# A change to a kernel

A Trainium2 kernel in raw Bass. Each change is traced through the code before it is run; then its result is given, and at the end why.

## The inputs

From the reference program:

~~~python
D_MODEL = 1024
BATCH = 1
SEQ = 512
DEPTH = 1
POOL_WINDOWS = (2, 4, 8, 16)
POOL_GROUPS = 4
POOL_GROUP_DIM = 128
POOL_WIDTH = POOL_GROUPS * POOL_GROUP_DIM
ATTN_HEADS = 8
ATTN_HEAD_DIM = 128
ATTN_WIDTH = ATTN_HEADS * ATTN_HEAD_DIM
KV_DIM = ATTN_HEAD_DIM
IDX_HEADS = 4
IDX_DIM = 64
TOPK_MAX = 256
Q_BLOCK = 128
N_BUCKETS = 32
MAX_DISTANCE = 128
N_MEM = 256
MEM_HEADS = 4
MEM_HEAD_DIM = 128
MEM_WIDTH = MEM_HEADS * MEM_HEAD_DIM
D_FF = -(-8 * D_MODEL // (3 * 256)) * 256
EPS = 1e-6
IN_SPLITS = (POOL_WIDTH, ATTN_WIDTH, KV_DIM, KV_DIM, IDX_HEADS * IDX_DIM, IDX_DIM, IDX_HEADS, D_MODEL, D_MODEL)
IN_WIDTH = sum(IN_SPLITS)
DEPTH_2 = 2
HEAD_DIM = 64
ATTN_WIDTH_2 = D_MODEL
N_Q_HEADS = ATTN_WIDTH_2 // HEAD_DIM
N_KV_HEADS = N_Q_HEADS // 4
Q_PER_KV = N_Q_HEADS // N_KV_HEADS
KV_WIDTH = N_KV_HEADS * HEAD_DIM
WINDOW = 128
ATTN_BLOCK = 128
D_INNER = D_MODEL
SSM_HEAD_DIM = 64
N_SSM_HEADS = D_INNER // SSM_HEAD_DIM
N_SSM_GROUPS = 2
D_STATE = 128
def setup_inputs(seed=0):
    out = dict(first_inputs(seed))
    for name, value in second_inputs(seed + 1).items():
        if name != "x":
            out[name + "_2"] = value
    return out
def setup_inputs(seed=0):
    import zlib
    import numpy as np
    out = dict(_drawn_inputs(seed))
    spreads = {}
    factors = {'norm_mix_post': 3.158,
     'pool_scale': 2.955,
     'norm_mem_pre': 3.69,
     'norm_mem_post': 3.562,
     'norm_ffn_pre': 3.335,
     'norm_ffn_post': 4.828,
     'conv_b_2': 7.653,
     'd_skip_2': 3.964,
     'ssm_norm_w_2': 24.552,
     'sinks_2': 4.912}
    for name, (base, spread) in spreads.items():
        noise = np.random.default_rng([zlib.crc32(name.encode()), seed]).standard_normal(out[name].shape)
        drawn = base * np.exp(spread * noise) if base else spread * noise
        out[name] = __import__('jax').numpy.asarray(drawn.astype(out[name].dtype))
    for name, factor in factors.items():
        out[name] = (out[name] * factor).astype(out[name].dtype)
    return out
~~~

## The kernel

This version passes the check below. Parts that the changes do not touch are left out, as marked.

~~~python
from contextlib import ExitStack
import numpy as np
import concourse.bass as bass
from concourse import mybir
F32 = mybir.dt.float32
F32R = mybir.dt.float32r
I32 = mybir.dt.int32
ALU = mybir.AluOpType
ACT = mybir.ActivationFunctionType
AX = mybir.AxisListType.X
P = 128
T = 512
NT = T // P
D = 1024
KD = D // P
BLOCKS = 8
RING = 4
KB = 1024
EPS1 = 1e-6
EPS2 = 1e-5
NEG = -1e30
TAKEN = -3e38
TOPK = 128
ALPHA = 4.0 ** 0.25
POOL_WINDOWS = (2, 4, 8, 16)
D_FF = 2816
KF = D_FF // P
NM = 256
WARM = 4
C_ID, C_ONE, C_CAUS, C_TRIL, C_DIST, C_HOT, C_INV, C_SLOPE = 0, 128, 256, 384, 512, 896, 1280, 1344
C_N = 1360
(Q_MIXPRE, Q_MIXPOST, Q_MEMPRE, Q_MEMKV, Q_MEMPOST, Q_FFNPRE, Q_FFNPOST, Q_PSCALE, Q_TAB) = \
    (0, 8, 16, 24, 32, 40, 48, 56, 60)
Q_N = 68
L_CW, L_CB, L_SKIP, L_NORM, L_LNG, L_LNB, L_SINK, L_DTB, L_ALOG, L_N = 0, 48, 60, 68, 76, 84, 92, 108, 109, 110
class Signal:
    def __init__(self, sem, step=1):
        self.sem, self.step, self.n, self.at = sem, step, 0, {}
    def add(self, *key):
        self.n += self.step
        assert self.at.setdefault(key, self.n) == self.n, key
        return self.sem, self.step
    def __call__(self, *key):
        return self.sem, self.at.get(key, 1)
class Counting:
    def nothing(self, *a, **k):
        return self
    matmul = transpose = activation = tensor_tensor = tensor_scalar = scalar_tensor_tensor = nothing
    tensor_copy = tensor_reduce = tensor_tensor_scan = reciprocal = max = match_replace = memset = nothing
    dma_start = wait_ge = then_inc = nothing
DMA_SIGNALS = ("par", "con", "lpar", "mem", "strip", "stored_rows", *(f"x{k}" for k in range(KD)),
# ... lines 52 to 58 stand in the diff
    "lo", "summed", "scaled", "step", "indexed", "chosen", "masked", "evened", "moved", "gated", "updated",
    "convolved", "decay", "chunked", "merged",
)
class Memory:
    def __init__(self, nc, ctx, ins, out):
        base = (nc.sbuf_base + 63) // 64 * 64
        def at(name, kb, shape, dt=F32):
            size = 4 * int(np.prod(shape[1:]))
            assert base + kb * KB + size <= nc.sbuf_top, (name, kb, size)
            return nc.alloc_sbuf_tensor_at(name, shape, dt, offset=base + int(kb * KB))
        self.ins, self.out = ins, out
        self.bank, self.unit = {}, {}
        self.X = at("X", 0, [P, KD, T])
        self.RAW = at("RAW", 16, [P, RING, BLOCKS * P])
        self.WH = at("WH", 32, [P, RING, BLOCKS * P], F32R)
        self.WL = at("WL", 48, [P, RING, BLOCKS * P], F32R)
        self.AH = at("AH", 64, [P, KD, T], F32R)
        self.AL = at("AL", 80, [P, KD, T], F32R)
        self.SUMS = at("SUMS", 111.5 + 92.5, [P, T])
        self.SQ = at("SQ", 96, [P, 2, T])
        self.RSTD = at("RSTD", 100, [P, 2, T])
        self.CON = at("CON", 104, [P, C_N])
        self.PAR = at("PAR", 109.375, [P, Q_N])
        self.LPARS = at("LPARS", 109.75, [P, 2, L_N])
        self.SINKB = at("SINKB", 110.6875, [P, 2, 16])
        self.ST = at("ST", 111.125, [P, 64])
        self.ONES = at("ONES", 111.375, [P, 8])
        Z = 111.5
        self.IDENT = self.CON[:, C_ID:C_ID + P]
        self.ONEC = self.CON[:, C_ONE:C_ONE + 1]
        self.psum = [ctx.enter_context(nc.psum_tensor(f"bank{b}", [P, T], F32)) for b in range(8)]
        self.kT = at("kT", Z + 0, [P, T])
        self.vTM = at("vTM", Z + 2, [P, NT, P])
        self.MSK = at("MSK", Z + 4, [P, 1280])
        self.STRIP = at("STRIP", Z + 9, [P, 8, 256])
# ... lines 94 to 156 left out
def over(t, n, w):
    return t.unsqueeze(2).to_broadcast([P, n, w])
# ... lines 159 to 162 left out
def sync_program(e, m, s, n_units):
    for u in range(n_units):
# ... lines 165 to 167 left out
        if u < RING:
            for k in ((1,), (2, 3), (4, 5), (6, 7))[u]:
                e.dma_start(m.X[:, k, :], m.ins["x"][:, k, :]).then_inc(*s[f"x{k}"].add())
# ... lines 171 to 173 left out
    for k in range(KD):
        e.wait_ge(*s["copied"]("ln", 1, k))
        e.dma_start(m.out[:, k, :], m.X[:, k, :]).then_inc(*s["stored"].add(k))
    e.wait_ge(*s["stored"](KD - 1))
def gpsimd_program(e, m, s, n_units):
    e.memset(m.UP[:, 0, 0:T], 0.0).then_inc(*s["zeros"].add())
    e.memset(m.ONES[:, :], 1.0).then_inc(*s["ones"].add())
    e.wait_ge(*s["rowed"]())
    e.dma_start(m.ins["scratch"], m.ROW[0:8, :].unsqueeze(1).to_broadcast([8, P, 384])).then_inc(*s["stored_rows"].add())
    for u in range(m.unit.get(("mixed", 3), 0) + 2, m.unit.get(("a", KD - 1), 0) + 1 + 1):
        e.wait_ge(*s["unit_hi"](u))
        e.tensor_tensor(m.WL[:, u % RING, :], m.RAW[:, u % RING, :], m.WH[:, u % RING, :].bitcast(F32), ALU.subtract).then_inc(
            *s["unit_low"].add(u))
    e.wait_ge(*s["stored_rows"]())
    e.dma_start(m.STRIP[:, :, :], m.ins["scratch"].rearrange("h p c -> h (p c)")[:, 127:127 + P * 383]
                .rearrange("h (p c) -> p h c", c=383)[:, :, 0:256]).then_inc(*s["strip"].add())
    for L in range(2):
        e.wait_ge(*s["decay"](L))
        e.dma_start(m.ins["decays"][L], m.acF[0:16, :]).then_inc(*s["rates"].add(L))
        e.wait_ge(*s["rates"](L))
        def decays(c, g):
            if c or g:
                e.wait_ge(*s["exped"]("decays", L, c if g else c - 1, 1 - g))
            e.dma_start(m.A[:, :, :], m.ins["decays"][L, 8 * g:8 * g + 8, c * P:(c + 1) * P].partition_broadcast(P)).then_inc(
                *s["rates_spread"].add(L, c, g))
        def weights(c, t):
            e.wait_ge(*s["moved"]("winweight", L, c, t))
            e.dma_start(m.ins["weights"][L, c, t].rearrange("h q p -> (h q) p"), m.WROW[t][:, :]).then_inc(
                *s["weights"].add(L, c, t))
            e.wait_ge(*s["weights"](L, c, t))
            if c:
                e.wait_ge(*s["evened"]("win", L, c - 1, t))
            elif t:
                e.wait_ge(*s["turned"]("dt", L))
            for hh in range(2):
                i = e.dma_start(m.WSP[t][64 * hh:64 * hh + 64, :],
                                m.ins["weights"][L, c, t, hh].rearrange("q p -> (q p)").partition_broadcast(64))
                i.then_inc(*s["weights_spread"].add(L, c, t, hh))
        decays(0, 0)
        for c in range(NT):
            decays(c, 1)
            weights(c, 0)
# ... lines 216 to 221 stand in the diff
    place = {"block": 0, "tile": 0}
    A_hi, A_lo = (lambda k: m.AH[:, k, :]), (lambda k: m.AL[:, k, :])
    def free(b):
        if b in emptied:
            e.wait_ge(*emptied[b])
    def product(o, hi, lo, nk, key, ks=None, cols=P, more=False, need=None, parts="hl"):
        for k in ks or range(nk):
            u, b = divmod(place["block"], BLOCKS)
            if b == 0 and "h" in parts:
                e.wait_ge(*split(m, s, u))
            if need:
                need(k)
            wh, wl = (t[:, u % RING, b * P:b * P + cols] for t in (m.WH, m.WL))
            if "h" in parts:
                w = e.matmul(o, wh, hi(k), start=k == 0, stop=False, skip_group_check=True)
                if b == 0 and u:
                    w.then_inc(*s["unit_read"].add(u - 1))
                w = e.matmul(o, wl, hi(k), start=False, stop=False, skip_group_check=True)
            if "l" in parts:
                w = e.matmul(o, wh, lo(k), start=False, stop=k == nk - 1, skip_group_check=True)
                if k == nk - 1:
                    w.then_inc(*s["tile"].add(*key))
                    m.unit[key] = u
            done = b == BLOCKS - 1 or (k == nk - 1 and not more)
            place["block"] = (u + 1) * BLOCKS if done else place["block"] + 1
    def next_bank():
        place["tile"] += 1
        return place["tile"] % 2
    def dense(hi, lo, nk, key, reader, n=T, **how):
        b = m.bank[key] = next_bank()
        free(b)
        product(psum[b][0:how.get("cols", P), 0:n], hi, lo, nk, key, **how)
        emptied[b] = s[reader](*key)
    def group(hi, lo, nk, keys, reader, stage, between=None, before=None):
        m.bank.update((key, 2 + i) for i, key in enumerate(keys))
        for k in range(nk):
# ... lines 258 to 261 left out
            for i, key in enumerate(keys):
                if k == 0:
                    free(2 + i)
# ... lines 265 to 271 left out
        for i, key in enumerate(keys):
            emptied[2 + i] = s[reader](*key)
    def mm(o, l, r, start, stop):
        return e.matmul(o, l, r, start=start, stop=stop, skip_group_check=True)
    def turn(o, a):
        k = a.shape[0]
        return e.transpose(o, a, m.IDENT[0:k, 0:k])
    def keep_at_work(n):
        free(5)
        for i in range(n):
            mm(psum[5][:, 0:256], m.IDENT, m.CON[:, 0:256], True, True)
    def total(key, n=KD, nt=NT):
        e.wait_ge(*s["summed"](key, n - 2))
        free(7)
        for q in range(nt):
            mm(psum[7][:, q:q + 1], m.SUMS[:, q * P:(q + 1) * P], m.ONEC, q == 0, False)
        e.wait_ge(*s["squared"](key, n - 1))
        for q in range(nt):
            w = mm(psum[7][:, q:q + 1], m.SQ[:, (n - 1) % 2, q * P:(q + 1) * P], m.ONEC, False, True)
        w.then_inc(*s["total"].add(key))
        emptied[7] = s["step"](key, "v")
    def spread(key, slot, c=None, nt=NT):
        c = 36 + 8 * slot if c is None else c
        e.wait_ge(*s["step"](key, "root"))
        free(6)
        for q in range(nt):
            w = mm(psum[6][:, q * P:(q + 1) * P], m.ST[:, c + q:c + q + 1].to_broadcast([P, P]), m.IDENT, q == 0, True)
        w.then_inc(*s["spread"].add(key))
        emptied[6] = s["updated"]("x", key, KD - 1) if key in ("out", "memout", "down") else s["rstd"](key)
    def shifted_total(L, k):
        e.wait_ge(*s["updated"]("z", L, k))
        first = k == KD - 2
        if first:
            free(6)
        for q in range(NT):
            w = mm(psum[6][:, q:q + 1], m.X[:, k, q * P:(q + 1) * P], m.ONEC, first and q == 0, not first)
        if first:
            e.wait_ge(*s["summed"](("ln", L), k))
            free(7)
            src = m.SUMS
        else:
            w.then_inc(*s["total"].add("rest", L))
            emptied[6] = s["step"](("ln", L), "rest")
            e.wait_ge(*s["squared"](("ln", L), k))
            src = m.SQ[:, k % 2, :]
        for q in range(NT):
            w = mm(psum[7][:, q:q + 1], src[:, q * P:(q + 1) * P], m.ONEC, first and q == 0, not first)
# ... lines 319 to 332 stand in the diff
    def mix_total():
        e.wait_ge(*s["con"]())
        total("mix")
    group(A_hi, A_lo, KD, [("ki",), ("qi", 0), ("qi", 1), ("k",)], "scaled", ("mix",), between=mix_total)
    dense(A_hi, A_lo, KD, ("v",), "scaled")
    spread("mix", 0)
    e.wait_ge(*s["scaled"]("ki"))
    for q in range(NT):
        w = e.transpose(psum[2][:, q * 4:q * 4 + 4], m.kI[64:68, q * P:(q + 1) * P], m.IDENT[64:68, 64:68])
    w.then_inc(*s["turned"].add("w"))
    emptied[2] = s["indexed"]("w")
    dense(A_hi, A_lo, KD, ("pool", 0), "scaled")
    e.wait_ge(*s["scaled"]("v"))
    free(5)
    for q in range(NT):
        w = turn(psum[5][:, q * P:(q + 1) * P], m.vF[:, q * P:(q + 1) * P])
    w.then_inc(*s["turned"].add("v"))
    emptied[5] = s["copied"]("v")
    def index_scores(q, heads=range(4)):
        keys = (q + 1) * P
        e.wait_ge(*s["scaled"]("qi", 1))
        e.wait_ge(*s["indexed"]("k"))
        for h in heads:
            half, b = slice(64 * (h % 2), 64 * (h % 2) + 64), 2 + h % 2
            free(b)
            mm(psum[b][:, 0:keys], m.qI[half, h // 2, q * P:(q + 1) * P], m.kI[half, 0:keys], True, True).then_inc(
                *s["scores"].add("index", q, h))
            emptied[b] = s["relu"](q, h)
    index_scores(1)
    for g in range(4):
        if g < 3:
            dense(A_hi, A_lo, KD, ("pool", g + 1), "scaled")
        if g == 0:
            free(4)
            mm(psum[4][0:8, 0:384], m.PAR[0:32, Q_TAB:Q_TAB + 8], m.CON[0:32, C_HOT:C_HOT + 384], True, True).then_inc(
                *s["rows"].add())
            emptied[4] = s["rowed"]()
# ... lines 370 to 392 left out
    def logits(h):
        t = h % 2
        e.wait_ge(*s["scaled"]("q", h))
        for q, (b, c, last) in ((0, (2, 0, 0)), (2, (2, 128, 1)), (1, (3, 0, 1)), (3, (4, 0, 1))):
            keys = (q + 1) * P
            if c == 0:
                free(b)
            w = mm(psum[b][:, c:c + keys], m.qC[:, t, q * P:(q + 1) * P], m.kT[:, 0:keys], c == 0, True)
            if last:
                w.then_inc(*s["scores"].add("att", h, b))
        for b in (2, 3, 4):
            emptied[b] = s["masked"](h, b)
    def turn_probs(h):
        t = h % 2
        e.wait_ge(*s["evened"](h))
        for b, blocks in ((5, (0,)), (6, (1, 3)), (7, (2,))):
            free(b)
# ... lines 410 to 415 left out
            emptied[b] = s["moved"](h) if b == 6 else s["copied"]("pt", h, b)
    def weigh_values(h):
# ... lines 418 to 421 left out
        free(b)
        for kb in range(NT):
            w = mm(psum[b][:, kb * P:T], m.vTM[:, kb, :], m.PT[:, t, TURN_AT[kb]:TURN_AT[kb] + T - kb * P],
                   kb == 0, kb == NT - 1)
        w.then_inc(*s["values"].add("att", h))
        emptied[b] = s["lo"]("att", h)
# ... lines 428 to 452 left out
    spread("memrows", 0, c=48, nt=2)
    for j in range(4):
        dense(lambda k: m.MH[:, k, :], lambda k: m.ML[:, k, :], KD, ("km", j), "scaled", n=NM,
              need=lambda k: e.wait_ge(*s["lo"]("memrows", k)))
        if j == 1:
            spread("out", 1)
    keep_at_work(8)
# ... lines 460 to 463 left out
    def value_unit(v):
        u = place["block"] // BLOCKS
        e.wait_ge(*split(m, s, u))
        for kk in range(2):
            k = 2 * v + kk
            for t in range(2):
                o, tk, w = psum[vb[t]][:, :], slice(t * P, (t + 1) * P), slice(kk * T, (kk + 1) * T)
                if k == 0:
                    free(vb[t])
                first = mm(o, m.MH[:, k, tk], m.WH[:, u % RING, w], k == 0, False)
                if kk == 0 and t == 0:
                    first.then_inc(*s["unit_read"].add(u - 1))
                mm(o, m.MH[:, k, tk], m.WL[:, u % RING, w], False, False)
                last = mm(o, m.ML[:, k, tk], m.WH[:, u % RING, w], False, k == KD - 1)
                if k == KD - 1:
                    last.then_inc(*s["tile"].add("vm", t))
                    emptied[vb[t]] = s["scaled"]("vm", t)
        place["block"] += BLOCKS
    def mem_logits(h):
        e.wait_ge(*s["scaled"]("qm", h))
        e.wait_ge(*s["scaled"]("km", 3))
        for q in range(NT):
            b = 2 + 2 * (h % 2) + q // 2
            if q % 2 == 0:
                free(b)
            w = mm(psum[b][:, (q % 2) * NM:(q % 2 + 1) * NM], m.qM[:, h, q * P:(q + 1) * P], m.kM[:, h, :],
                   q % 2 == 0, True)
            if q % 2:
                w.then_inc(*s["scores"].add("mem", h, q))
                emptied[b] = s["exped"]("mem", h, q)
    def mem_turn(h):
        t = h % 2
        e.wait_ge(*s["evened"]("mem", h))
        for b in range(2):
            free(b)
# ... lines 499 to 501 left out
            emptied[b] = s["moved"]("mem", h) if b else s["copied"]("pmt", h)
    def mem_values(h):
# ... lines 504 to 506 left out
        free(6)
        for b in range(2):
            w = mm(psum[6][:, :], m.vM[:, b, h * P:(h + 1) * P], m.PMT[:, h % 2, b * T:(b + 1) * T], b == 0, b == 1)
        w.then_inc(*s["values"].add("mem", h))
        emptied[6] = s["lo"]("mematt", h)
    value_unit(0)
    spread("mem", 0)
# ... lines 514 to 535 left out
    keep_at_work(4)
    spread("memout", 1)
    keep_at_work(5)
    group(A_hi, A_lo, KD, [("gate", 0), ("up", 0), ("gate", 1), ("up", 1)], "scaled", ("ffn",),
          between=lambda: total("ffn"))
    spread("ffn", 0)
# ... lines 542 to 548 left out
    keep_at_work(4)
    spread("down", 1)
    keep_at_work(5)
    for L in range(2):
# ... lines 553 to 558 left out
        for j in range(4, 12):
            dense(A_hi, A_lo, KD, ("xbc", L, j), "convolved")
            if j == 4:
                for i in range(2):
                    e.wait_ge(*s["copied"]("vw", L, i))
                    free(3 + i)
# ... lines 565 to 567 left out
                    emptied[3 + i] = s["moved"]("vw", L, i)
            if j == 6:
                e.wait_ge(*s["decay"](L))
                free(2)
                for c in range(NT):
# ... lines 573 to 575 left out
                    w = mm(psum[2][:, 128 + 16 * c:144 + 16 * c],
                           m.acF[0:16, (c + 1) * P - 1:(c + 1) * P].to_broadcast([16, P]), m.IDENT[0:16, 0:16], True, True)
                w.then_inc(*s["turned"].add("dt", L))
                emptied[2] = s["moved"]("dt", L)
# ... lines 580 to 582 left out
        def win_logits(c, t):
            e.wait_ge(*s["copied"]("qw", L, c, t))
            for q in (1, 2, 3, 0):
                for hh in range(2):
                    half = slice(64 * hh, 64 * hh + 64)
                    b, c0, n = 2 + 2 * hh + WIN_AT[q] // T, WIN_AT[q] % T, 256 if q else P
                    if c0 == 0:
                        free(b)
                    w = mm(psum[b][:, c0:c0 + n], m.qW[half, t, q * P:(q + 1) * P],
# ... lines 592 to 594 left out
            for hh in range(2):
                for b in (2 + 2 * hh, 3 + 2 * hh):
                    emptied[b] = s["masked"]("win", L, c, t, hh, b)
        def win_turn(c, t):
            for hh in range(2):
                pw = [m.PW[hh][:, WIN_AT[q]:WIN_AT[q] + (256 if q else P)] for q in range(NT)]
                e.wait_ge(*s["exped"]("win", L, c, t, hh))
                for kb in range(NT):
                    b, c0 = 2 + 2 * hh + kb // 2, (kb % 2) * 256
                    if c0 == 0:
                        free(b)
# ... lines 606 to 608 left out
                    if kb % 2:
                        w.then_inc(*s["turned"].add("win", L, c, t, hh, b))
                        emptied[b] = s["copied"]("pwt", L, c, t, hh, b)
        def win_weights(c, t):
            b = m.bank["winweight", L, c, t] = next_bank()
            e.wait_ge(*s["step"]("winweight", L, c, t))
            free(b)
            turn(psum[b][0:8, 0:P], m.ST[:, 48 + 8 * t:56 + 8 * t]).then_inc(*s["turned"].add("winweight", L, c, t))
            emptied[b] = s["moved"]("winweight", L, c, t)
        def win_values(c, t):
            e.wait_ge(*s["copied"]("pwt", L, c, t, 0, 3))
            e.wait_ge(*s["copied"]("pwt", L, c, t, 1, 5))
            free(6)
            for q in range(NT):
                for back in range(2 if q else 1):
                    for hh in range(2):
                        at = (q - 1) * 256 + P if back else q * 256
                        w = mm(psum[6][64 * hh:64 * hh + 64, q * P:(q + 1) * P],
# ... lines 627 to 629 left out
            emptied[6] = s["gated"]("win", L, c, t)
        def gate_half(c, t, part, b):
            if part == 0:
                m.bank["za", L, c, t] = b
                free(b)
            product(psum[b][:, :], A_hi, A_lo, KD, ("za", L, c, t), ks=range(4 * part, 4 * part + 4), more=part == 0)
            emptied[b] = s["gated"]("za", L, c, t)
        def chunk_begin(c):
            ck = slice(c * P, (c + 1) * P)
            b = m.bank["cb", L, c] = next_bank()
            free(b)
            for g in range(2):
                mm(psum[b][:, g * P:(g + 1) * P], m.bF[:, g, ck], m.cF[:, g, ck], g == 0, True)
# ... lines 643 to 645 left out
            emptied[b] = s["copied"]("bt", L, c)
        def chunk_x(c, g):
            b = m.bank["x", L, c, g] = next_bank()
            free(b)
# ... lines 650 to 652 left out
            emptied[b] = s["chunked"]("xdt", L, c, g)
        def chunk_state(c, g):
# ... lines 655 to 658 left out
            free(7)
            mm(psum[7][:, :], m.bT[:, c % 2, g, :], m.XDD[:, :], True, True).then_inc(*s["chunk"].add("state", L, c, g))
            emptied[7] = s["chunked"]("pv", L, c, g)
        def chunk_out(c, g):
            e.wait_ge(*s["chunked"]("mx", L, c, g))
            free(7)
            for h in range(8):
                hd = g * 8 + h
                o = psum[7][64 * (h % 2):64 * (h % 2) + 64, (h // 2) * P:(h // 2 + 1) * P]
                if c:
                    mm(o, m.PV[:, hd * 64:(hd + 1) * 64], m.CEX[:, h, :], h < 2, False)
                w = mm(o, m.XDT[:, hd * 64:(hd + 1) * 64], m.MX[:, h, :], h < 2 and c == 0, True)
            w.then_inc(*s["chunk"].add("y", L, c, g))
            emptied[7] = s["chunked"]("y", L, c, g)
# ... lines 673 to 703 left out
        for j in range(KD):
# ... lines 705 to 709 left out
            if j == 6:
                spread(("ssm", L, 0), 1)
        banks = [next_bank(), next_bank()]
        m.bank.update({("z", L, 0): banks[0], ("z", L, 1): banks[1]})
        O_hi, O_lo = (lambda k: m.OH[:, k, :]), (lambda k: m.OL[:, k, :])
        def two_tiles(ks):
            for k in ks:
                at = place["block"]
                for part in ("hi", "lo"):
                    e.wait_ge(*s[part]("layerout", L, k))
                    place["block"] = at
                    for i in range(2):
                        if k == 0 and part == "hi":
                            free(banks[i])
                        product(psum[banks[i]][:, :], O_hi, O_lo, 2 * KD, ("z", L, i), ks=[k], more=True, parts=part[0])
                        emptied[banks[i]] = s["updated"]("z", L, i)
        two_tiles(range(3))
        total(("ssm", L, 1), n=4)
        two_tiles(range(3, KD))
        spread(("ssm", L, 1), 0)
        two_tiles(range(KD, 2 * KD))
        for j in range(2, KD - 2):
            dense(O_hi, O_lo, 2 * KD, ("z", L, j), "updated")
        def shift():
            e.wait_ge(*s["summed"]("z", L, KD - 3))
            free(6)
            mm(psum[6][:, :], m.CON[:, C_ONE:C_ONE + P], m.SUMS[:, :], True, True).then_inc(*s["total"].add("shift", L))
            emptied[6] = s["rstd"]("shift", L)
        for j, at, between in ((KD - 2, 4, shift), (KD - 1, 2 * KD - 4, lambda: shifted_total(L, KD - 2))):
            key = ("z", L, j)
            b = m.bank[key] = next_bank()
            free(b)
            product(psum[b][:, :], O_hi, O_lo, 2 * KD, key, ks=range(at), more=True)
            between()
# ... lines 744 to 751 stand in the diff
    return place["block"] // BLOCKS
def scalar_program(e, m, s, n_units):
    fed = [0]
    def feed(last):
        for u in range(fed[0], min(last + 1, n_units)):
            e.wait_ge(*s[f"raw{u % RING}"](u))
            if u >= RING:
                e.wait_ge(*s["unit_read"](u - RING))
            e.activation(m.WH[:, u % RING, :], m.RAW[:, u % RING, :], ACT.Copy).then_inc(*s["unit_hi"].add(u))
        fed[0] = max(fed[0], last + 1)
    def bank(*key):
        return m.psum[m.bank[key]][:, :]
    def copy(o, src, signal, *key, scale=1.0):
        e.activation(o, src, ACT.Copy, scale=scale).then_inc(*s[signal].add(*key))
    def square(key, k, src, nt=NT):
        w = nt * P
        if k > 2:
            e.wait_ge(*s["summed"](key, k - 2))
        o = m.SQ[:, k % 2, 0:w] if k else m.SUMS[:, 0:w]
        e.activation(o, src, ACT.Square).then_inc(*s["squared"].add(key, k))
    def rstd(key, slot, nt=NT):
        e.wait_ge(*s["spread"](key))
        copy(m.RSTD[:, slot, 0:nt * P], m.psum[6][:, 0:nt * P], "rstd", key)
    def tanh(o, src, *key, scale=0.5):
        e.activation(o, src, ACT.Tanh, scale=scale).then_inc(*s["tanhed"].add(*key))
    def feed_group(first, k):
        if k % 2:
            feed(first + 3 + k // 2)
    def x_group(stage, gain, update, first):
        for k in range(KD):
            e.wait_ge(*s["updated"]("x", update, k))
            copy(m.AH[:, k, :], m.X[:, k, :], "hi", stage, k, scale=gain(k))
            square(stage, k, m.X[:, k, :])
            feed_group(first, k)
    def project(stage, Y, j):
        e.wait_ge(*s["tile"](stage, j))
        square(stage, j, bank(stage, j))
        copy(Y[:, j, :], bank(stage, j), "copied", stage, j)
    e.dma_start(m.PAR[:, :], m.ins["par"]).then_inc(*s["par"].add())
    e.dma_start(m.X[:, 0, :], m.ins["x"][:, 0, :]).then_inc(*s["x0"].add())
    e.wait_ge(*s["par"]())
    for k in range(KD):
# ... lines 794 to 796 left out
        copy(m.AH[:, k, :], m.X[:, k, :], "hi", "mix", k, scale=m.PAR[:, Q_MIXPRE + k:Q_MIXPRE + k + 1])
        square("mix", k, m.X[:, k, :])
    feed(m.unit["v",] + 3)
    rstd("mix", 0)
    feed(m.unit["pool", 0] + 3)
    e.wait_ge(*s["turned"]("v"))
    copy(m.vTM[:, :, :].rearrange("p a b -> p (a b)"), m.psum[5][:, :], "copied", "v")
# ... lines 804 to 814 left out
    for g in range(4):
        e.wait_ge(*s["step"]("pooled", g))
        copy(m.BH[:, g, :], m.UP[:, 1 + g % 2, 16:T + 16], "hi", "pooled", g)
        feed(m.unit["pool", g] + 4)
        if g == 0:
            e.wait_ge(*s["rows"]())
            copy(m.ROW[0:8, :], m.psum[4][0:8, 0:384], "rowed")
# ... lines 822 to 827 left out
    for g in range(4):
        e.wait_ge(*s["tile"]("mixed", g))
        copy(m.BH[:, 4 + g, :], bank("mixed", g), "hi", "mixed", g, scale=m.PAR[:, Q_PSCALE + g:Q_PSCALE + g + 1])
# ... lines 831 to 840 left out
    def exponents(h):
        t = h % 2
        for q in (1, 2, 3, 0):
            pr = m.PR[:, t, MASK_AT[q]:MASK_AT[q] + (q + 1) * P]
            e.wait_ge(*s["step"]("max", h, q))
            e.activation(pr, pr, ACT.Exp, bias=m.ST[:, 4 * t + q:4 * t + q + 1],
                         accum_out=m.ST[:, 8 + 4 * t + q:9 + 4 * t + q]).then_inc(*s["exped"].add("att", h, q))
        feed(m.unit["q", h] + 3)
    def probs_out(h):
        for b, c, n in ((5, TURN_AT[0], 512), (7, TURN_AT[2], 256)):
            e.wait_ge(*s["turned"]("att", h, b))
            copy(m.PT[:, h % 2, c:c + n], m.psum[b][:, 0:n], "copied", "pt", h, b)
    def att_hi(h):
        e.wait_ge(*s["values"]("att", h))
        copy(m.BH[:, h, :], bank("att", h), "hi", "att", h)
# ... lines 856 to 875 left out
    for k in range(KD):
        e.wait_ge(*s["step"]("merge", k))
        copy(m.AH[:, k, :], m.G[:, k, :], "hi", "merged", k, scale=0.5)
# ... lines 879 to 882 left out
    for k in range(KD):
        copy(m.MH[:, k, :], m.memX[:, k, :], "hi", "memrows", k, scale=m.PAR[:, Q_MEMKV + k:Q_MEMKV + k + 1])
# ... lines 885 to 896 left out
    rstd("memrows", 0, nt=2)
# ... lines 898 to 900 left out
    rstd("mem", 0)
    vm = m.unit["qm", 0] + 1
    feed(vm + 3)
    def mem_exponents(h):
# ... lines 905 to 908 left out
        for q in range(NT):
            b = 2 + 2 * t + q // 2
            e.activation(m.PM[:, t, q * NM:(q + 1) * NM], m.psum[b][:, (q % 2) * NM:(q % 2 + 1) * NM], ACT.Exp,
                         scale=ATT_SCALE, bias=m.ST[:, 4 * t + q:4 * t + q + 1],
                         accum_out=m.ST[:, 8 + 4 * t + q:9 + 4 * t + q]).then_inc(*s["exped"].add("mem", h, q))
    def mem_probs_out(h):
        e.wait_ge(*s["turned"]("mem", h, 0))
        copy(m.PMT[:, h % 2, 0:T], m.psum[0][:, :], "copied", "pmt", h)
    def mem_hi(h):
        e.wait_ge(*s["values"]("mem", h))
        copy(m.MAH[:, h, :], m.psum[6][:, :], "hi", "mematt", h)
# ... lines 920 to 941 left out
    rstd("ffn", 0)
# ... lines 943 to 946 left out
    def d_hi(j):
        e.wait_ge(*s["scaled"]("up", j))
        copy(m.DH[:, j, :], m.HG[:, j % 2, :], "hi", "d", j, scale=0.5)
# ... lines 950 to 961 left out
    for k in range(KD):
        e.wait_ge(*s["updated"]("x", "down", k))
        copy(m.AH[:, k, :], m.X[:, k, :], "hi", "layer", 0, k)
        feed_group(m.unit["down", KD - 1] + 1, k)
    for L in range(2):
# ... lines 967 to 979 left out
        def key_value(name, o, i):
            e.wait_ge(*s["tile"](name, L, i))
            copy(o[:, i, :], bank(name, L, i), "copied", name, L, i)
            feed(m.unit[name, L, i] + 4)
        for j in range(1, 12):
# ... lines 985 to 1000 left out
            if j == 3:
                e.activation(m.ST[0:16, 56:57], m.LPARS[0:16, L, L_ALOG:L_ALOG + 1], ACT.Exp).then_inc(
# ... lines 1003 to 1012 left out
        def win_query(c, t):
            e.wait_ge(*s["tile"]("qw", L, c, t))
            copy(m.qW[:, t, :], bank("qw", L, c, t), "copied", "qw", L, c, t)
            feed(m.unit["qw", L, c, t] + 3)
        def b_turned(c):
            e.wait_ge(*s["chunk"]("cb", L, c))
            e.wait_ge(*s["chunked"]("cbt", L, c))
            copy(m.bT[:, c % 2, :, :].rearrange("p a b -> p (a b)"), bank("cb", L, c)[:, 256:512], "copied", "bt", L, c)
        def win_exponents(c, t, hh):
            z, hc = 12 * (2 * t + hh), (c * 2 + t) * 2 + hh
            e.wait_ge(*s["step"]("winmax", L, c, t, hh))
            for q in range(NT):
                pw = m.PW[hh][:, WIN_AT[q]:WIN_AT[q] + (256 if q else P)]
                e.activation(pw, pw, ACT.Exp, scale=0.125, bias=m.ST[:, z + q:z + q + 1],
                             accum_out=m.ST[:, z + 4 + q:z + 5 + q])
            e.activation(m.ST[:, z + 8:z + 12], m.ST[:, z:z + 4], ACT.Exp, bias=m.SINKB[:, L, hc:hc + 1]).then_inc(
                *s["exped"].add("win", L, c, t, hh))
        def win_probs_out(c, t):
            for hh in range(2):
                for b, c0, n in ((2 + 2 * hh, 0, 512), (3 + 2 * hh, 512, 384)):
                    e.wait_ge(*s["turned"]("win", L, c, t, hh, b))
                    copy(m.PWT[hh][:, c0:c0 + n], m.psum[b][:, 0:n], "copied", "pwt", L, c, t, hh, b)
# ... lines 1035 to 1067 left out
        def out_hi(k):
# ... lines 1069 to 1071 left out
            copy(m.OH[:, k, :], src, "hi", "layerout", L, k)
        for j in range(KD):
            if j == 6:
                rstd(("ssm", L, 0), 1)
            e.wait_ge(*s["tile"]("zs", L, j))
            if j == KD - 1:
                out_hi(0)
                out_hi(1)
            if j > 1:
                e.wait_ge(*s["step"]("ssm y", L, j - 2))
            elif j == 0:
                e.wait_ge(*s["chunk"]("y", L, NT - 1, 0))
                e.wait_ge(*s["evened"]("win", L, NT - 1, 0))
            tanh(m.ACV[:, j % 2, :], bank("zs", L, j), "zs", L, j)
            feed(m.unit["zs", L, j] + 3)
            e.wait_ge(*s["step"]("ssm y", L, j))
            if j == 4:
                e.wait_ge(*s["total"](("ssm", L, 0)))
            square(("ssm", L, j // 4), j % 4, m.XS[:, j, :])
        first = m.unit["zs", L, KD - 1] + 1
        for k in range(2, KD + 4):
            out_hi(k)
            if k in (3, 9, 11):
                feed(first + {3: 3, 9: 4, 11: 5}[k])
        rstd(("ssm", L, 1), 0)
        for k in range(KD + 4, 2 * KD):
            out_hi(k)
        last = m.unit["z", L, KD - 3]
        feed(last + 3)
        e.wait_ge(*s["total"]("shift", L))
        copy(m.RSTD[:, 0, :], m.psum[6][:, :], "rstd", "shift", L, scale=1.0 / ((KD - 2) * P))
        feed(last + 4)
        for k in range(KD):
            e.wait_ge(*s["updated"]("z", L, k) if k > KD - 3 else s["step"]("centred", L, k))
# ... lines 1106 to 1111 stand in the diff
                         bias=m.LPARS[:, L, L_LNB + k:L_LNB + k + 1]).then_inc(*s["copied"].add("ln", L, k))
            if L == 0:
                e.wait_ge(*s["copied"]("ln", L, k))
                copy(m.AH[:, k, :], m.X[:, k, :], "hi", "layer", 1, k)
                feed_group(m.unit["z", 0, KD - 1] + 1, k)
def vector_program(e, m, s, n_units):
    ST = m.ST
    fed = [0]
    def feed(last):
        for u in range(fed[0], min(last + 1, n_units)):
            j = u % RING
            if low_by_gpsimd(m, u):
                continue
            e.wait_ge(*s["unit_hi"](u))
            e.tensor_tensor(m.WL[:, j, :], m.RAW[:, j, :], m.WH[:, j, :].bitcast(F32), ALU.subtract).then_inc(
                *s["unit_split"].add(u))
        fed[0] = max(fed[0], last + 1)
    def feed_group(first, k):
        if k > 1 and k % 2:
            feed(first + 2 + k // 2)
    R0, R1 = m.RSTD[:, 0, :], m.RSTD[:, 1, :]
    def bank(*key):
        return m.psum[m.bank[key]][:, :]
    def stt(o, a, c, b, op0, op1):
        return e.scalar_tensor_tensor(out=o, in0=a, scalar=c, in1=b, op0=op0, op1=op1)
    def step(*key):
        return s["step"].add(*key)
    def after(*key):
        e.wait_ge(*s["step"](*key))
    def low(o, src, hi, *key, scale=1.0):
        e.wait_ge(*s["hi"](*key))
        stt(o, src, scale, hi.bitcast(F32), ALU.mult, ALU.subtract).then_inc(*s["lo"].add(*key))
    def add_square(key, k, nt=NT):
        w = nt * P
# ... lines 1146 to 1149 left out
    def inverse_root(key, slot, eps, scale=1.0 / D, nt=NT, c=None):
        c = 36 + 8 * slot if c is None else c
        v, r, t, u = ST[:, 32:32 + nt], ST[:, c:c + nt], ST[:, 40:40 + nt], ST[:, 52:52 + nt]
# ... lines 1153 to 1155 left out
        root(key, v, r, t, u)
    def root(key, v, r, t, u):
# ... lines 1158 to 1168 left out
        stt(r, t, 1.875, r, ALU.add, ALU.mult).then_inc(*step(key, "near root"))
        after(key, "near root")
# ... lines 1171 to 1174 left out
        stt(r, t, 1.5, r, ALU.add, ALU.mult).then_inc(*step(key, "root"))
# ... lines 1176 to 1178 left out
    def update(stage, Y, gain, k):
        stt(Y[:, k, :], Y[:, k, :], m.PAR[:, gain + k:gain + k + 1], m.psum[6][:, :], ALU.mult, ALU.mult).then_inc(*step("y", stage, k))
        after("y", stage, k)
        e.tensor_tensor(m.X[:, k, :], m.X[:, k, :], Y[:, k, :], ALU.add).then_inc(*s["updated"].add("x", stage, k))
    def x_lo(stage, base, k):
        low(m.AL[:, k, :], m.X[:, k, :], m.AH[:, k, :], stage, k, scale=m.PAR[:, base + k:base + k + 1])
        if k > 1:
            add_square(stage, k - 1)
    def x_group(stage, base, before, Y, gain, first):
        e.wait_ge(*s["spread"](before))
# ... lines 1189 to 1206 left out
    e.wait_ge(*s["rstd"]("mix"))
    scaled(m.kI[0:68, :], bank("ki")[0:68, :], "ki", by=m.RSTD[0:68, 0, :])
# ... lines 1209 to 1253 left out
    for g, win in enumerate(POOL_WINDOWS):
# ... lines 1255 to 1266 left out
        stt(src[:, N0:N1], src[:, N0:N1], 1.0 / win, U[:, N0:N1], ALU.mult, ALU.subtract).then_inc(*step("mean", g))
        after("mean", g)
        e.tensor_tensor(src[:, N0:N0 + 16], dst[:, N0:N0 + 16], U[:, N0:N0 + 16], ALU.subtract).then_inc(*step("pooled", g))
# ... lines 1270 to 1309 left out
    def masks(h):
# ... lines 1311 to 1319 left out
        e.tensor_tensor(near, near, m.STRIP[:, h:h + 1, :].to_broadcast([P, 3, 256]), ALU.add)
        near = m.PR[:, t, MASK_AT[0]:MASK_AT[0] + P]
        e.tensor_tensor(near, near, m.STRIP[:, h, P:256], ALU.add).then_inc(*step("near", h))
    def maxima(h):
        t = h % 2
        after("near", h)
        for q in (1, 2, 3, 0):
            e.tensor_reduce(ST[:, 4 * t + q:4 * t + q + 1], m.PR[:, t, MASK_AT[q]:MASK_AT[q] + (q + 1) * P], AX, ALU.max,
                            negate=True).then_inc(*step("max", h, q))
    def normalise(h):
        t = h % 2
        den = ST[:, 8 + 4 * t:12 + 4 * t]
# ... lines 1332 to 1403 left out
    e.wait_ge(*s["rstd"]("memrows"))
    for j in range(4):
        scaled(m.kM[:, j, :], bank("km", j)[:, 0:NM], "km", j, by=m.RSTD[:, 0, 0:NM])
# ... lines 1407 to 1409 left out
    e.wait_ge(*s["rstd"]("mem"))
    for h in range(4):
        scaled(m.qM[:, h, :], bank("qm", h), "qm", h)
    def mem_logits(h):
        t = h % 2
        mx = ST[:, 4 * t:4 * t + 4]
# ... lines 1416 to 1421 left out
    def mem_normalise(h):
        t = h % 2
        den = ST[:, 8 + 4 * t:12 + 4 * t]
# ... lines 1425 to 1441 left out
    for t in range(2):
        e.wait_ge(*s["tile"]("vm", t))
        e.tensor_scalar(m.vM[:, t, :], bank("vm", t), ST[:, 48 + t:49 + t], None, ALU.mult, ALU.bypass).then_inc(
# ... lines 1445 to 1468 left out
    e.wait_ge(*s["rstd"]("ffn"))
# ... lines 1470 to 1486 left out
        for L in range(2):
# ... lines 1488 to 1506 left out
    e.wait_ge(*s["spread"]("down"))
    for k in range(KD):
        update("down", m.YF, Q_FFNPOST, k)
        low(m.AL[:, k, :], m.X[:, k, :], m.AH[:, k, :], "layer", 0, k)
        feed_group(m.unit["down", KD - 1] + 1, k)
    for L in range(2):
# ... lines 1513 to 1530 left out
        dt, a16 = m.dtF[0:16, :], ST[0:16, 56:57]
        def decay_steps(n):
# ... lines 1533 to 1539 left out
            elif n == 2:
# ... lines 1541 to 1543 left out
                e.tensor_tensor(e1, e1, t1, ALU.subtract).then_inc(*step("rest", L))
# ... lines 1545 to 1555 left out
            elif n == 4:
                after("rate", L)
                e.wait_ge(*s["ones"]())
                for c in range(NT):
                    ck = slice(c * P, (c + 1) * P)
                    i = e.tensor_tensor_scan(m.acF[0:16, ck], m.ONES[0:16, 0:1].to_broadcast([16, P]), v[:, ck], 0.0,
# ... lines 1562 to 1566 left out
        for j in range(1, 12):
# ... lines 1568 to 1593 left out
            if j == 8:
# ... lines 1595 to 1598 left out
                e.tensor_tensor(m.TM[:, 3, :], m.TM[:, 2, :], m.TM[:, 1, :], ALU.subtract).then_inc(*step("end", L))
# ... lines 1600 to 1602 left out
        def chunk_begin(c):
            e.wait_ge(*s["chunk"]("cb", L, c))
            e.tensor_tensor(m.CBT[:, :, :], bank("cb", L, c)[:, 0:256].rearrange("p (g l) -> p g l", g=2),
                            m.CON[:, C_TRIL:C_TRIL + P].unsqueeze(1).to_broadcast([P, 2, P]), ALU.mult).then_inc(
# ... lines 1607 to 1612 left out
        def win_logits(c, t, hh):
            z, hc, b = 12 * (2 * t + hh), (c * 2 + t) * 2 + hh, 2 + 2 * hh
            PW, slope, mx = m.PW[hh], m.CON[:, C_SLOPE + hc:C_SLOPE + hc + 1], ST[:, z:z + 4]
            e.wait_ge(*s["scores"]("win", L, c, t, hh, b))
            stt(PW[:, 0:512].rearrange("p (a b) -> p a b", a=2),
                m.CON[:, C_DIST:C_DIST + 256].unsqueeze(1).to_broadcast([P, 2, 256]), slope,
# ... lines 1619 to 1629 left out
        def win_weights(c, t):
            pair = ST[:, 24 * t:24 * t + 24].rearrange("p (h a) -> p h a", h=2)
# ... lines 1632 to 1635 left out
            e.reciprocal(ST[:, 48 + 8 * t:56 + 8 * t].rearrange("p (h a) -> p h a", h=2), den).then_inc(
                *step("winweight", L, c, t))
        def chunk_decays(c, g):
# ... lines 1639 to 1641 left out
            i = e.tensor_tensor(m.MX[:, :, :], m.MX[:, :, :], m.CBT[:, g:g + 1, :].to_broadcast([P, 8, P]), ALU.mult)
            if c:
                i = e.tensor_tensor(m.CEX[:, :, :], m.CEX[:, :, :],
                                    m.cF[:, g:g + 1, c * P:(c + 1) * P].to_broadcast([P, 8, P]), ALU.mult)
# ... lines 1646 to 1725 left out
        def gain(k, slot):
            y = m.XS[:, k, :]
            stt(y, y, LP[:, L_NORM + k:L_NORM + k + 1], m.RSTD[:, slot, :], ALU.mult, ALU.mult).then_inc(*step("gain", L, k))
# ... lines 1729 to 1731 left out
        for j in range(KD):
# ... lines 1733 to 1755 left out
            if j == 6:
                e.wait_ge(*s["rstd"](("ssm", L, 0)))
# ... lines 1758 to 1768 left out
                feed(first + 4 + k // 2)
        e.wait_ge(*s["rstd"](("ssm", L, 1)))
        for k in range(4, KD):
            gain(k, 0)
            out_lo(KD + k)
        for j in range(KD - 2):
            if j > 1:
                feed(m.unit["z", L, j] + 3)
            else:
                feed(m.unit["z", L, 0] + 3 + j)
            e.wait_ge(*s["tile"]("z", L, j))
            stt(m.X[:, j, :], m.X[:, j, :], ALPHA, bank("z", L, j), ALU.mult, ALU.add).then_inc(*s["updated"].add("z", L, j))
            if j:
                e.wait_ge(*s["updated"]("z", L, j))
                if j > 1:
                    e.wait_ge(*s["summed"]("z", L, j - 1))
                e.tensor_tensor(m.SUMS[:, :], m.X[:, 0, :] if j == 1 else m.SUMS[:, :], m.X[:, j, :], ALU.add).then_inc(
                    *s["summed"].add("z", L, j))
        last = m.unit["z", L, KD - 3]
        e.wait_ge(*s["rstd"]("shift", L))
        for j in (KD - 2, KD - 1):
            stt(m.X[:, j, :], m.X[:, j, :], ALPHA, R0, ALU.mult, ALU.subtract).then_inc(*step("short", L, j))
        feed(last + 4)
        for j in range(KD - 2):
            e.tensor_tensor(m.X[:, j, :], m.X[:, j, :], R0, ALU.subtract).then_inc(*step("centred", L, j))
            if j > 1:
                add_square(("ln", L), j - 1)
        feed(last + 5)
        for j in (KD - 2, KD - 1):
            e.wait_ge(*s["tile"]("z", L, j))
            after("short", L, j)
            e.tensor_tensor(m.X[:, j, :], m.X[:, j, :], bank("z", L, j), ALU.add).then_inc(*s["updated"].add("z", L, j))
            if j == KD - 2:
                add_square(("ln", L), j - 1)
                feed(last + 6)
# ... lines 1804 to 1810 stand in the diff
        e.tensor_tensor(t, d, d, ALU.mult).then_inc(*step(key, "rest squared"))
        after(key, "rest squared")
        e.tensor_scalar(t, t, -EPS2, None, ALU.add, ALU.bypass).then_inc(*step(key, "less eps"))
        e.wait_ge(*s["total"](key))
        after(key, "less eps")
# ... lines 1816 to 1832 stand in the diff
def build(nc, ins, out, n_units):
    ctx = ExitStack()
    with ctx:
        s = {n: Signal(ctx.enter_context(nc.semaphore(f"s_{n}")), 16 if n in DMA_SIGNALS else 1) for n in SIGNALS}
        m = Memory(nc, ctx, ins, out)
        for engines in ([Counting()] * 5, (nc.tensor, nc.scalar, nc.vector, nc.gpsimd, nc.sync)):
            for signal in s.values():
                signal.n = 0
            pe, act, dve, pool, sp = engines
            assert tensor_program(pe, m, s) == n_units
            scalar_program(act, m, s, n_units)
            vector_program(dve, m, s, n_units)
            gpsimd_program(pool, m, s, n_units)
            sync_program(sp, m, s, n_units)
def _tiles(w, group=P):
    k, n = w.shape
    return [[w[a:a + P, c:c + P] for a in range(0, k, P)] for c in range(0, n, P)]
def _units(blocks):
    res = []
    for a in range(0, len(blocks), BLOCKS):
        u = np.zeros((P, BLOCKS, P), np.float32)
        for j, b in enumerate(blocks[a:a + BLOCKS]):
            u[:b.shape[0], j, :b.shape[1]] = b
        res.append(u.reshape(P, BLOCKS * P))
    return res
PAIRS = [(8 * t + j, 8 * t + 4 + j) for j in range(4) for t in range(2)]
HEADS = [h for pair in PAIRS for h in pair]
def _stream(w):
    s = []
    win = w["w_in"]
    c = np.cumsum([0, 512, 1024, 128, 128, 256, 64, 4, 1024, 1024])
    cut = lambda m, a, b: m[:, a:b]
    pool, q, k, v, qi, kiw, gp, ga = (cut(win, c[0], c[1]), cut(win, c[1], c[2]), cut(win, c[2], c[3]),
                                     cut(win, c[3], c[4]), cut(win, c[4], c[5]), cut(win, c[5], c[7]),
                                     cut(win, c[7], c[8]), cut(win, c[8], c[9]))
    flat = lambda t: [b for col in t for b in col]
    add = lambda t: s.extend(_units(flat(t)))
    each = lambda t: [s.extend(_units(col)) for col in t]
    add_group = lambda t: s.extend(_units([col[k] for k in range(len(t[0])) for col in t]))
    add_group(_tiles(np.concatenate([kiw, np.zeros((D, P - 68), np.float32), qi, k], axis=1)))
# ... lines 1873 to 1904 left out
    for L in range(2):
# ... lines 1906 to 1927 left out
def _constants():
    import math
    con = np.zeros((P, C_N), np.float32)
# ... lines 1931 to 1951 left out
def _params(w):
    par = np.zeros((P, Q_N), np.float32)
# ... lines 1954 to 1959 left out
    lp = np.zeros((P, 2, L_N), np.float32)
    for L in range(2):
# ... lines 1962 to 1989 left out
~~~

## The check

Each version is built for the chip and then run in the instruction-level simulator with its race detector on. The run must end, and the outputs must be finite and agree with the reference within bounds. A version can fail by a data race, a semaphore race, a deadlock, NaN or inf, wrong values, a read of memory that it has not written, or a refusal by the build. The simulator fills memory that was never written with NaN and refuses most reads of bytes that still belong to an earlier tile.

## Change 1, to the kernel above

~~~diff
--- before.py
+++ after.py
@@ -52,7 +52,7 @@
                *(f"raw{j}" for j in range(RING)), "rates", "rates_spread", "weights", "weights_spread", "stored")
 SIGNALS = (
     *DMA_SIGNALS,
-    "ones", "zeros",
+    "rest_off", "ones", "zeros",
     "unit_hi", "unit_split", "unit_low",
     "unit_read", "tile", "total", "spread", "turned", "scores", "values", "rows", "chunk",
     "hi", "squared", "rstd", "copied", "relu", "rowed", "exped", "tanhed", "conv_begun",
@@ -216,6 +216,9 @@
             if c < NT - 1:
                 decays(c + 1, 0)
             weights(c, 1)
+        e.wait_ge(*s["rstd"]("rest", L))
+        for k in range(3, KD):
+            e.tensor_tensor(m.X[:, k, :], m.X[:, k, :], m.RSTD[:, 1, :], ALU.subtract).then_inc(*s["rest_off"].add(L, k))
 def tensor_program(e, m, s):
     psum = m.psum
     emptied = {}
@@ -319,14 +322,13 @@
         if not first:
             w.then_inc(*s["total"].add(("ln", L)))
             emptied[7] = s["step"](("ln", L), "v")
-    def shifted_spread(L):
-        for b, c, made in ((6, 44, "root"), (7, 60, "offset")):
-            e.wait_ge(*s["step"](("ln", L), made))
-            free(b)
-            for q in range(NT):
-                w = mm(psum[b][:, q * P:(q + 1) * P], m.ST[:, c + q:c + q + 1].to_broadcast([P, P]), m.IDENT, q == 0, True)
-            w.then_inc(*s["spread"].add(("ln", L), b))
-            emptied[b] = s["step"]("offset", L, KD - 1)
+    def shifted_spread(L, b, c, made, reader):
+        e.wait_ge(*s["step"](("ln", L), made))
+        free(b)
+        for q in range(NT):
+            w = mm(psum[b][:, q * P:(q + 1) * P], m.ST[:, c + q:c + q + 1].to_broadcast([P, P]), m.IDENT, q == 0, True)
+        w.then_inc(*s["spread"].add(("ln", L), b))
+        emptied[b] = reader
     e.wait_ge(*s["zeros"]())
     for i in range(WARM):
         mm(psum[7][:, :], m.UP[:, 0, 0:P], m.UP[:, 0, 0:T], True, True)
@@ -744,8 +746,8 @@
             product(psum[b][:, :], O_hi, O_lo, 2 * KD, key, ks=range(at, 2 * KD))
             emptied[b] = s["updated"](*key)
         shifted_total(L, KD - 1)
-        keep_at_work(4)
-        shifted_spread(L)
+        shifted_spread(L, 6, 56, "rest", s["step"]("rest off", L, 2))
+        shifted_spread(L, 7, 44, "root", s["step"]("offset", L, KD - 1))
         if L == 0:
             keep_at_work(5)
         place["tile"] += place["tile"] % 2
@@ -1106,6 +1108,8 @@
             square(("ln", L), k, m.X[:, k, :])
             if k in (1, 5, 6):
                 feed(last + {1: 5, 5: 6, 6: 7}[k])
+        e.wait_ge(*s["spread"](("ln", L), 6))
+        copy(m.RSTD[:, 1, :], m.psum[6][:, :], "rstd", "rest", L)
         for k in range(KD):
             e.wait_ge(*s["step"]("offset", L, k))
             e.activation(m.X[:, k, :], m.X[:, k, :], ACT.Identity, scale=m.LPARS[:, L, L_LNG + k:L_LNG + k + 1],
@@ -1804,7 +1808,7 @@
                 add_square(("ln", L), j)
                 feed(last + 7)
         key = ("ln", L)
-        v, r, t, u, d, dr = (ST[:, c:c + NT] for c in (32, 44, 40, 52, 56, 60))
+        v, r, t, u, d = (ST[:, c:c + NT] for c in (32, 44, 40, 52, 56))
         e.wait_ge(*s["total"]("rest", L))
         e.tensor_scalar(d, m.psum[6][:, 0:NT], 1.0 / D, None, ALU.mult, ALU.bypass).then_inc(*step(key, "rest"))
         after(key, "rest")
@@ -1816,17 +1820,16 @@
         stt(v, m.psum[7][:, 0:NT], 1.0 / D, t, ALU.mult, ALU.subtract).then_inc(*step(key, "v"))
         after(key, "v")
         root(key, v, r, t, u)
-        after(key, "root")
-        e.tensor_tensor(dr, d, r, ALU.mult).then_inc(*step(key, "offset"))
         e.wait_ge(*s["spread"](key, 6))
+        for j in range(3):
+            x = m.X[:, j, :]
+            e.tensor_tensor(x, x, m.psum[6][:, :], ALU.subtract).then_inc(*step("rest off", L, j))
+        e.wait_ge(*s["spread"](key, 7))
         for j in range(KD + 1):
             if j < KD:
                 x = m.X[:, j, :]
-                e.tensor_tensor(x, x, m.psum[6][:, :], ALU.mult).then_inc(*step("even", L, j))
-                after("even", L, j)
-                if j == 0:
-                    e.wait_ge(*s["spread"](key, 7))
-                e.tensor_tensor(x, x, m.psum[7][:, :], ALU.subtract).then_inc(*step("offset", L, j))
+                e.wait_ge(*s["step"]("rest off", L, j) if j < 3 else s["rest_off"](L, j))
+                e.tensor_tensor(x, x, m.psum[7][:, :], ALU.mult).then_inc(*step("offset", L, j))
             if L == 0 and j:
                 low(m.AL[:, j - 1, :], m.X[:, j - 1, :], m.AH[:, j - 1, :], "layer", 1, j - 1)
                 feed_group(m.unit["z", 0, KD - 1] + 1, j - 1)
~~~

### Trace

**1. The hunks, in order.**
- SIGNALS gains `"rest_off"`, step 1, not a DMA signal.
- GpSimd, at the end of each L: waits `rstd("rest", L)`, then subtracts `RSTD[:, 1, :]` from X tiles 3 to 7, adding `rest_off`.
- `shifted_spread` now makes one bank per call, from parameters.
- TensorE: `keep_at_work(4)` (bank 5) goes. Bank 6 is made from ST 56:60 after `"rest"`, then bank 7 from ST 44:48 after `"root"`.
- ScalarE: after the squares, waits `spread(("ln", L), 6)` and copies psum[6] to RSTD slot 1.
- VectorE: `dr` (ST 60:64) goes.
- VectorE: the "offset" product goes. Tiles 0 to 2 subtract psum[6], then all eight multiply by psum[7].

**2. Arithmetic.** The old form was x·r − d·r, with `dr` equal to d·r. The new form is (x − d)·r. VectorE covers j = 0, 1, 2 and GpSimd `range(3, KD)` covers 3 to 7, so each tile is subtracted exactly once. The two forms agree to rounding.

**3. Names and counts.** In the counting pass a missing key gives 1, and in the second pass `at` is full. `rest_off` counts 1 to 5 for L = 0 (k = 3 to 7) and 6 to 10 for L = 1, all from one engine. The spread key `(("ln", L), 6)` is identical at the add and at both waits. `rstd("rest", L)` is added by ScalarE and is distinct from `("shift", L)`. Each name resolves to its own value.

**4. Is ST 56:60 ready, and kept, for the bank 6 spread?** `tensor_scalar(d, ...)` writes it and adds step `(key, "rest")`, which TensorE waits for. The next printed writer is ScalarE's A_log exponent into `ST[0:16, 56:57]` at L = 1, j = 3. ScalarE has passed the wait on spread 6 of L = 0 by then. `root` receives 32, 44, 40 and 52, each four wide, so it stays below 56.

**5. Does the bank 6 spread overwrite the rest sums?** `shifted_total` leaves `emptied[6] = step(("ln", L), "rest")`, and `free(6)` waits for it. VectorE's only printed read of those sums is the instruction that adds that step. The four matmuls write columns 0:128 through 384:512 with start only on q = 0, so the later ones find clear bits and overwrite. Bank 7 waits for `"v"` through `free(7)` and for `"root"`.

**6. Can GpSimd overwrite X too early?** For k = 3 it writes X tile 3 after `rstd("rest")`.
- ScalarE's squares of all eight tiles come before that copy in its strict FIFO queue.
- Those squares wait for `centred` (k up to 5) and `updated` (6 and 7), which orders VectorE's writes.
- TensorE's reads of X tiles 6 and 7 precede `total("rest", L)`, which VectorE waits for before making d.

The middle trip k = 5 and last trip k = 7 have the same chain. Operands are fp32 in SBUF, legal for GpSimd.

**7. RSTD slot 1.** Its earlier use is the ssm gain of tiles 0 to 3 on VectorE, far before d is made, so the copy follows it through step "rest" and spread 6. The next write, for L = 1, follows ScalarE's waits on `offset` of L = 0. Those offsets wait for `rest_off(0, 3..7)`, so GpSimd has finished reading.

**8. VectorE's own X writes.** Tiles 0 to 2 are written after `total(key)`, which needs `squared(key, 7)`, after all squares. The loop then waits for `step("rest off", L, j)` for j < 3 and `rest_off(L, j)` otherwise. For j = 7 the wait is `rest_off` 5 at L = 0. ScalarE's Identity waits for `offset` of the same tile. Each hand-over is covered.

**9. Deadlock?** TensorE's rest spread needs only step "rest", added before VectorE waits for `total(key)`. TensorE has already issued that total. ScalarE's copy needs spread 6, GpSimd needs the copy, and VectorE needs GpSimd. GpSimd reaches this point after `weights(3, 1)` and the already consumed window work; nothing before it needs the offsets of the same L. There is no cycle. The removed `keep_at_work(4)` carried only a `free(5)` wait and produced nothing read.

**10. Who reads bank 6 after the new spread?** There are now two readers:
- ScalarE: `e.wait_ge(*s["spread"](("ln", L), 6))`, then `copy(m.RSTD[:, 1, :], m.psum[6][:, :], "rstd", "rest", L)`.
- VectorE: `e.wait_ge(*s["spread"](key, 6))`, then three `tensor_tensor(x, x, m.psum[6][:, :], ALU.subtract)`.

Both cover all 128 partitions and 512 columns. Does anything order them? VectorE's chain before its first read is total, v, root steps, spread 6; none waits for `rstd("rest", L)`. ScalarE's chain is squares, spread 6, copy; it waits for no "rest off" before the copy. VectorE first meets a signal behind the copy at `rest_off(L, 3)`, after its three reads.

The Trainium skill's PSUM page says that two engines on one bank and quadrant at once raise `PSUM_COLLISION`, ScalarE read with VectorE read included, and that colliding reads mostly return wrong data.

**11. Could timing keep them apart?** The copy starts when spread 6 lands. VectorE meanwhile runs the chain of small root steps and may arrive during the copy or after it. That is an accident of durations, not an order. Elsewhere `b_turned` has ScalarE wait for `chunked("cbt", L, c)` before reading the bank VectorE read. That wait also serves the bank's release, so it does not by itself prove how read pairs are judged.

**12. Is bank 6 released too early?** `emptied[6]` is `step("rest off", L, 2)`, which does not cover ScalarE's copy. The next printed user is the window work of the next layer, whose products need `hi("layer", 1, k)`, issued by ScalarE after the copy. That hazard closes.

**13. Weighing.** Arithmetic, counts, X hand-overs and RSTD reuse hold. The remaining fault is the unordered pair of bank 6 reads by ScalarE and VectorE, present in both layers, first met at L = 0. A bank conflict is the forecast. The doubt is whether a read against a read is reported when durations may separate them.

Verdict before the run: it fails with a data race (chance of passing: 35 in 100).

### Result

The version failed with a data race.

~~~text
PsumBankConflict: PSUM bank conflict (core 0): DVE READ(bank6) and the earlier Activation READ(bank6) both use PSUM bank 6, partitions 0-31, and nothing orders them: the earlier instruction is Activation instruction #782 and engine DVE is only synchronized with Activation instructions through #781.
Prior Instruction I-10664 : ACT Activation wait:S[s_spread]>=10 out=[dt.float32@RSTD_57_set+512:[[1024, 128], [1, 512]]] in=[dt.float32@bank6_set:[[512, 128], [1, 512]], 0, 1, 0] func=ActivationFunctionType.Copy  update:S[s_rstd]++1
Current Instruction I-13931 : DVE TensorTensor wait:S[s_spread]>=10 out=[dt.float32@X_49_set:[[4096, 128], [1, 512]]] in=[dt.float32@X_49_set:[[4096, 128], [1, 512]], dt.float32@bank6_set:[[512, 128], [1, 512]]] op=AluOpType.subtract  update:S[s_step]++1
~~~

## Trying a fix

Step 10 found this pair. Activation instruction #782 (I-10664) is the copy of bank 6 into RSTD slot 1; I-13931 on DVE is the first "rest off" subtract. Both wait only for s_spread>=10, so DVE must instead wait for the copy's own s_rstd increment.

~~~diff
--- before.py
+++ after.py
@@ -1821,5 +1821,5 @@
         after(key, "v")
         root(key, v, r, t, u)
-        e.wait_ge(*s["spread"](key, 6))
+        e.wait_ge(*s["rstd"]("rest", L))
         for j in range(3):
             x = m.X[:, j, :]
~~~

The copy follows ScalarE's wait for spread 6, so waiting for its increment orders VectorE after both the matmuls and the copy, in both layers. It also puts "rest off" 2, which releases bank 6, after both readers. The copy needs no later VectorE step, so no cycle appears, and no count changes. The remaining risk is a fault that the first message hid, in GpSimd's use of X or in the left-out lines. Chance of passing: 90 in 100.

The patched version passed the check.

The run confirms that waiting for `rstd("rest", L)` orders the two readers of bank 6 and brings no deadlock; the patched version was not run on a chip. The patch cures the fault and keeps all of the change's arithmetic. It gives up any overlap of ScalarE's copy with VectorE's first three subtractions. `"rest off"` 2, which releases the bank, now also follows the copy.

## Why change 1 failed

The rule comes from the skill's PSUM page and from the checker: accesses by two engines to one bank and quadrant need an order, and two reads count too. Before change 1, ScalarE did not read the bank 6 spread at all, so VectorE was its one reader and had no second reader to be ordered against.

On a chip the same pair can collide, with the outcome that step 10 cites from that page. Harm needs the reads to overlap in time; the root chain before VectorE's read may keep them apart (not run).

The trace in hindsight. Step 10 decided it. One detail of it is false: at L = 0 VectorE first meets a signal behind the copy at j = 1, where `low` waits for `hi("layer", 1, 0)`, which ScalarE issues after the copy, and not at `rest_off(L, 3)`. That wait also comes after the three reads, so the conclusion stands. The failing run settles the doubt in steps 11 and 13: the checker reports a read against a read when nothing orders them; its message names the missing order and no overlap in time. The pass of the patched version supports steps 3 to 9 as far as the simulator sees. Step 12's hazard is now closed by the release itself as well. Step 7's slot for the first gains leans on `rstd(("ssm", L, 0), 1)`, because the VectorE call is left out. Step 11's view of timing was a guess.

To carry over. When a change gives a PSUM bank a second reader on another engine, and the two reads touch a common quadrant, check that one reader waits, directly or through a chain of waits, for the other's read to complete; a shared wait on the producer does not order two reads.
